# A change to a kernel

A Trainium2 kernel in raw Bass. Each change is traced through the code before it is run; then its result is given, and at the end why.

## The inputs

From the reference program:

~~~python
D_MODEL = 1024
BATCH = 1
SEQ = 512
DEPTH = 2
N_EVEN = (DEPTH + 1) // 2
N_ODD = DEPTH // 2
NORM_EPS = 1e-6
SSD_HEAD_DIM = 64
SSD_HEADS = 16
SSD_GROUPS = 2
SSD_HEADS_PER_GROUP = SSD_HEADS // SSD_GROUPS
SSD_STATE = 128
SSD_CHUNK = 128
CONV_WIDTH = 4
D_SSM = SSD_HEADS * SSD_HEAD_DIM
CONV_DIM = D_SSM + 2 * SSD_GROUPS * SSD_STATE
GLA_HEADS = 4
GLA_KEY_DIM = D_MODEL // 2
GLA_VAL_DIM = D_MODEL
GLA_HEAD_K = GLA_KEY_DIM // GLA_HEADS
GLA_HEAD_V = GLA_VAL_DIM // GLA_HEADS
GLA_GATE_RANK = 16
GLA_GATE_NORM = 16.0
GLA_CHUNK = 64
IN_SIZES = (D_SSM, CONV_DIM, SSD_HEADS, GLA_KEY_DIM, GLA_KEY_DIM, GLA_VAL_DIM, GLA_VAL_DIM, GLA_GATE_RANK)
IN_COLS = sum(IN_SIZES)
MIX_WIDTH = D_SSM + GLA_VAL_DIM
MLA_HEADS = 16
MLA_NOPE = 64
MLA_ROPE = 32
MLA_V = 64
MLA_Q_RANK = 384
MLA_KV_RANK = 256
ROPE_THETA = 10000.0
ATTN_BLOCK = 128
FFN_HIDDEN = -(-(8 * D_MODEL) // (3 * 256)) * 256
CHUNK = 64
N_MIXERS = 2
RET_HEADS = 4
RET_QK_DIM = 256
RET_V_DIM = 512
EPS = 1e-6
def setup_inputs(seed=0):
    out = dict(first_inputs(seed))
    for name, value in second_inputs(seed + 1).items():
        if name != "x":
            out[name + "_2"] = value
    return out
def setup_inputs(seed=0):
    import zlib
    import numpy as np
    out = dict(_drawn_inputs(seed))
    spreads = {}
    factors = {'ssd_norm': 3.488,
     'gla_norm': 5.521,
     'mix_norm_odd': 8.0,
     'q_lora_norm': 8.0,
     'kv_lora_norm': 8.0,
     'q_nope_norm': 8.0,
     'q_rope_norm': 8.0,
     'k_nope_norm': 8.0,
     'k_rope_norm': 8.0,
     'mix_norm_2': 3.027,
     'ffn_norm_2': 4.25,
     'ret_out_norm_2': 6.954,
     'sb_q_norm_2': 108.08,
     'sb_k_norm_2': 105.608}
    for name, (base, spread) in spreads.items():
        noise = np.random.default_rng([zlib.crc32(name.encode()), seed]).standard_normal(out[name].shape)
        drawn = base * np.exp(spread * noise) if base else spread * noise
        out[name] = jnp.asarray(drawn.astype(out[name].dtype))
    for name, factor in factors.items():
        out[name] = (out[name] * factor).astype(out[name].dtype)
    return out
~~~

## The kernel

This version passes the check below. Parts that the changes do not touch are left out, as marked.

~~~python
import itertools
from contextlib import ExitStack
import concourse.bass as bass
from concourse import mybir
ALU = mybir.AluOpType
ACT = mybir.ActivationFunctionType
F32 = mybir.dt.float32
F32R = mybir.dt.float32r
I32 = mybir.dt.int32
AX_X = mybir.AxisListType.X
P = 128
T = 512
TB = T // P
D = 1024
KD = D // P
EPS = 1e-6
CHUNK = 2048
HID = 2816
HALF = HID // P // 2
# ... lines 20 to 27 left out
LAYERS = ("ssd", "gla", "ffn0", "mla", "ffn1", "ret", "ffn2", "sb", "ffn3")
def constants():
    import numpy as np
    f = np.float32
    r = np.arange(P)
    c = {}
    c["ident"] = np.eye(P, dtype=f)
# ... lines 35 to 42 stand in the diff
    b = np.zeros((P, 96), f)
    b[:64, :64] = 1.0 / 64
    b[64:96, 64:96] = 1.0 / 32
    c["blk96"] = b
    rot = np.zeros((P, 96), f)
# ... lines 48 to 51 left out
    general = c
    t = np.arange(T)
    ssd = {"reset128": np.repeat((t % 128 != 0).astype(f)[None], P, 0)}
    gla = {"reset64": np.repeat((t % 64 != 0).astype(f)[None], P, 0)}
    pos = np.arange(T, dtype=f)
    inv = (f(1.0) / (f(10000.0) ** (np.arange(0, 32, 2, dtype=f) / f(32)))).astype(f)
    ang = (pos[None, :] * inv[:, None]).astype(f)
    cos = np.ones((P, T), f)
# ... lines 60 to 62 left out
    mla = {"mla_cos": cos, "mla_sin": sin}
    inv = (f(1.0) / (f(10000.0) ** (np.arange(0, 128, dtype=f) / f(128)))).astype(f)
    ang = (pos[None, :] * inv[:, None]).astype(f)
    ret = {"ret_cos": np.cos(ang).astype(f), "ret_sin": np.sin(ang).astype(f)}
    lg = np.log(1.0 - 2.0 ** (-5.0 - np.arange(RET_HEADS)))
# ... lines 68 to 74 stand in the diff
        at[name] = (n, a.shape[1])
        n += a.shape[1]
    return at, n
def block(w, rows, cols):
    a = w[rows, cols]
# ... lines 80 to 83 left out
    return np.concatenate(parts, axis=1)
def weight_chunks(i, layers):
    import numpy as np
    out = []
    def add(a):
# ... lines 89 to 213 left out
def build_program(nc, x_in, weights, general_in, param_in, phase_in, out, general_at, param_at, phase_at, layers):
# ... lines 215 to 219 left out
    with ExitStack() as stack:
        def sb(name, shape, dt=F32):
            return stack.enter_context(nc.sbuf_tensor(name, shape, dt))
        def sem(name):
            return stack.enter_context(nc.semaphore(name))
        x = sb("x", [P, KD, T])
        h_hi = sb("h_hi", [P, KD, T], F32R)
        h_lo = sb("h_lo", [P, KD, T], F32R)
        a_hi = sb("a_hi", [P, HALF, T], F32R)
        a_lo = sb("a_lo", [P, HALF, T], F32R)
        raw = sb("raw", [P, 2, CHUNK])
# ... lines 231 to 236 left out
        ps = stack.enter_context(nc.psum_tensor("ps", [P, 8, T], F32))
        def const(name):
            at, n = general_at[name]
            return gen[:, at:at + n]
        def param(name, k=0, n=1):
            at, _ = param_at[name]
            return par[:, bass.ds(at + k, n)]
        used = [0]
        def take(n, **shape):
            at = used[0]
            used[0] += n
            assert used[0] <= scratch_len, (used[0], scratch_len)
            v = scr[:, at:at + n]
            if shape:
                names = " ".join(shape)
                v = v.rearrange(f"p ({names} rest) -> p {names} rest", **shape)
            return v
        ident, ones = const("ident"), const("ones")
        s_gen = sem("constants_loaded")
        s_phase = sem("phase_constants_loaded")
# ... lines 257 to 260 left out
        s_split = sem("chunk_split")
        s_used = sem("chunk_used")
# ... lines 263 to 269 left out
        s_res = sem("x_tile_updated")
        s_gate = sem("ffn_gate_scaled")
        s_silu = sem("ffn_silu_ready")
        s_ffn = sem("ffn_hidden_ready")
# ... lines 274 to 285 left out
        phase_order = [name for name in layers if name in phase_at]
# ... lines 287 to 307 left out
        def weight(slot, kb, ncols, k, c0, n, base=0):
            s = slice(base + k * ncols + c0, base + k * ncols + c0 + n)
            return w_hi[:, slot, s], w_lo[:, slot, s]
        def features(pe, out_ap, slot, ncols, c0, n, kb=KD, base=0, hi=h_hi, lo=h_lo, k0=0,
                     ready=None):
            return product(pe, out_ap, [(*weight(slot, kb, ncols, k, c0, n, base), hi[:, k0 + k, :], lo[:, k0 + k, :])
                                        for k in range(kb)], ready)
        def features2(pe, banks, slot, ready, hi=h_hi, lo=h_lo):
            for k in range(KD):
                pe.wait_ge(*ready[k])
                for half, bank in enumerate(banks):
                    wh, wl = weight(slot, KD, 256, k, half * P, P)
                    for i, (a, b) in enumerate(((wh, hi[:, k, :]), (wh, lo[:, k, :]), (wl, hi[:, k, :]))):
                        mm = pe.matmul(ps[:, bank, :], a, b, start=(k == 0 and i == 0), stop=(k == KD - 1 and i == 2))
            return mm
        def tokens(pe, out_ap, slot, ncols, c0, n, tb):
            s = slice(tb * P, (tb + 1) * P)
            terms = []
            for k in range(KD):
                wh, wl = weight(slot, KD, ncols, k, c0, n)
                terms.append((h_hi[:, k, s], h_lo[:, k, s], wh, wl))
            return product(pe, out_ap, terms)
        used[0] = 0
        norm_rstd = take(T)
        norm_tmp = take(4 * T, b=4)
        base_norm = used[0]
        norm_sq = scr[:, scratch_len - 8 * T:scratch_len].rearrange("p (k t) -> p k t", k=8)
        used[0] = 0
# ... lines 336 to 340 left out
        used[0] = base_norm
# ... lines 342 to 344 left out
        def phase_const(stage, name):
            at, n = phase_at[stage][name]
            return phase_buf[:, at:at + n]
        used[0] = 0
# ... lines 349 to 351 left out
        used[0] = base_norm + 512
# ... lines 353 to 381 left out
        s_conv, s_convo = sem("ssd_conv_summed"), sem("ssd_conv_out")
        s_bt, s_btok, s_cb, s_cbm = sem("ssd_b_turned"), sem("ssd_b_tokens"), sem("ssd_cb"), sem("ssd_cb_masked")
        s_bcur = sem("ssd_group_b")
        s_z = sem("ssd_z_silu")
# ... lines 386 to 388 left out
        s_y4, s_ysq, s_ysum, s_yr = sem("ssd_y_gated"), sem("ssd_y_square"), sem("ssd_y_mean"), sem("ssd_y_rstd")
        s_gcopy = sem("ssd_cur_released")
        used[0] = 0
# ... lines 392 to 397 left out
        used[0] = keep_gk
# ... lines 399 to 417 left out
        used[0] = base_norm + 1024
# ... lines 419 to 422 left out
        used[0] = base_norm + 1024
# ... lines 424 to 434 left out
        used[0] = 0
# ... lines 436 to 445 left out
        s_ms, s_mx, s_mp, s_mT, s_mpt = (sem("mla_scores"), sem("mla_max"), sem("mla_exp"),
# ... lines 447 to 449 left out
        used[0] = 0
# ... lines 451 to 454 left out
        used[0] = base_norm + 3072
# ... lines 456 to 459 left out
        RW = [T - kb * P for kb in range(TB)]
        RO = [sum(RW[:kb]) for kb in range(TB)]
# ... lines 462 to 464 left out
        s_rs, s_rp = sem("ret_scores"), sem("ret_scores_decayed")
        s_ro, s_rsq, s_rsum, s_rr, s_rdone = (sem("ret_o"), sem("ret_square"), sem("ret_square_summed"),
                                            sem("ret_rstd"), sem("ret_head_done"))
        r_oo = [r_q[:, 0, :], r_q[:, 1, :], r_k[:, 0, :], r_k[:, 1, :]]
# ... lines 469 to 492 stand in the diff
        def _(sp):
            sp.dma_start(x[:, :, :], x_in).then_inc(s_x, 16)
            for at, n_pairs, pair in chunk_runs(layers):
                with sp.Fori(at, at + n_pairs) as i:
                    for slot, width in enumerate(pair):
                        sp.wait_ge(s_split, 2 * i + slot + 1)
                        sp.dma_start(raw[:, slot, 0:width],
                                     weights[bass.ds(2 * i + slot, 1), :, 0:width].rearrange("a p n -> p (a n)"))\
                          .then_inc(s_raw[slot], 16)
            sp.wait_ge(s_res, 8 * n_res + 2)
# ... lines 503 to 507 left out
        def _(pool):
            pool.sem_inc(s_split, 2)
            for at, n_pairs, pair in chunk_runs(layers):
                with pool.Fori(at, at + n_pairs) as i:
                    for slot, width in enumerate(pair):
                        pool.wait_ge(s_raw[slot], 16 * i + 16)
                        pool.wait_ge(s_used, 2 * i + slot + 1)
                        pool.sem_inc(s_begun, 1)
                        for piece in pieces(width):
                            ins = pool.tensor_copy(w_hi[:, slot, piece], raw[:, slot, piece])
                        ins.then_inc(s_hi, 1)
                        pool.wait_ge(s_hi, 2 * i + slot + 1)
                        for piece in pieces(width):
                            ins = pool.tensor_tensor(w_lo[:, slot, piece], raw[:, slot, piece],
                                                     w_hi[:, slot, piece].bitcast(F32), ALU.subtract)
                        ins.then_inc(s_split, 1)
        @block.tensor
        def _(pe):
            pe.sem_inc(s_used, 2)
# ... lines 527 to 534 left out
            def chunk_split(c):
                pe.wait_ge(s_split, c + 3)
            def h_ready(name):
                return {k: (s_h, 8 * norm_of[name] + k + 1) for k in range(KD)}
            def ffn(name):
                n = ffn_before[name]
                for half in range(2):
                    c0 = first_chunk[name] + 19 * half
                    u0 = HALF * (n + half)
                    def hidden(m, b, slot, ready=None):
                        chunk_split(c0 + m)
                        pe.wait_ge(s_ffn, u0 + m + 1)
                        if ready:
                            features2(pe, (b, 2 + b), slot, ready).then_inc(s_used, 1)
                            return
                        features(pe, ps[:, b, :], slot, 256, 0, P)
                        features(pe, ps[:, 2 + b, :], slot, 256, P, P).then_inc(s_used, 1)
# ... lines 552 to 557 left out
                    pe.wait_ge(s_ffn, u0 + HALF + 1)
# ... lines 559 to 573 left out
            def ssd(c0):
# ... lines 575 to 626 left out
                def mix(u, j):
                    ahead = j < 3
# ... lines 629 to 671 left out
                def proj_qk(hd):
                    chunk_split(c0 + 3 * hd)
                    pe.wait_ge(s_gqk, hd + 1)
                    features(pe, ps[:, 0, :], slot(hd, 0), 256, 0, P)
                    features(pe, ps[:, 1, :], slot(hd, 0), 256, P, P).then_inc(s_used, 1)
                def proj_v(hd, tb):
                    if tb == 0:
                        chunk_split(c0 + 3 * hd + 1)
                        pe.wait_ge(s_gv, hd + 1)
                    return tokens(pe, ps[:, 2 + tb // 2, (tb % 2) * 256:(tb % 2) * 256 + 256], slot(hd, 1), 256, 0, 256, tb)
# ... lines 682 to 743 left out
            def mla(c0):
# ... lines 745 to 753 left out
                for k in range(5):
                    bank = 6 if k < 3 else 7
# ... lines 756 to 759 left out
                def proj_q(u, j, e, ready=None):
                    if e == 0:
                        chunk_split(c0 + 3 + u)
                    features(pe, ps[b96, e, :], (c0 + 3 + j) % 2, 192, 96 * e, 96, kb=3,
                             ready=ready)
# ... lines 765 to 767 left out
                def proj_k(j):
                    product(pe, ps[:, 2, :], [(*kv_weights(j, k, 0), h_hi[:, 3 + k, :], h_lo[:, 3 + k, :])
                                              for k in range(2)])
                def proj_v(u, j):
                    pe.wait_ge(s_mv, u + 1)
                    for tb in range(TB):
                        s = slice(tb * P, (tb + 1) * P)
                        mm = product(pe, ps[:, 3, s], [(h_hi[:, 3 + k, s], h_lo[:, 3 + k, s], *kv_weights(j, k, P))
                                                       for k in range(2)])
                    mm.then_inc(s_used, 1)
                def means(u):
                    pe.wait_ge(s_mev, u + 1)
                    for e in range(2):
                        pe.matmul(ps[b96, e, :], const("blk96")[b96, :], m_sq[b96, e, :], start=True, stop=True)
                    pe.matmul(ps[:, 2, :], const("blk64"), m_sq[:, 2, :], start=True, stop=True).then_inc(s_mm, 1)
# ... lines 783 to 787 left out
                def scores(u, s):
                    e, qb = divmod(s, TB)
                    pe.wait_ge(s_mp, 8 * u + s + 1)
                    pe.matmul(ps[:, 4 + s % 2, 0:(qb + 1) * P], m_q[b96, e, qb * P:(qb + 1) * P],
                              m_k[b96, e, 0:(qb + 1) * P], start=True, stop=True).then_inc(s_ms, 1)
# ... lines 793 to 799 left out
                def weighted(u, e):
                    pe.wait_ge(s_mpt, 8 * u + 4 * e + 5)
                    if e == 0:
                        pe.wait_ge(s_mv, u + 2)
                        pe.wait_ge(s_mod, u + 1)
                    r = slice(64 * e, 64 * e + 64)
                    for qb in range(TB):
                        s = slice(qb * P, (qb + 1) * P)
                        for kb in range(qb + 1):
                            mm = pe.matmul(ps[:, 7, qb * P + 64 * e:qb * P + 64 * e + 64], m_pt[:, kb, s], m_v[:, kb, r],
                                           start=(kb == 0), stop=(kb == qb), skip_group_check=True)
                    mm.then_inc(s_mo, 1)
# ... lines 812 to 845 left out
                pe.matmul(ps[b96, 4, :], const("rot96")[b96, :], m_kx[b96, :], start=True, stop=True).then_inc(s_mkrot, 1)
# ... lines 847 to 856 left out
            def ret(c0, half):
                pe.wait_ge(s_res, 8 * (res_before["ret"] + half) + 2)
                def head(j):
# ... lines 860 to 864 left out
                    features2(pe, (0, 1), slot[0], h_ready("ret")).then_inc(s_used, 1)
# ... lines 866 to 868 left out
                    features(pe, ps[:, 3, :], slot[1], 256, P, P).then_inc(s_used, 1)
                    pe.wait_ge(s_rp, 4 * hd + 1)
                    pe.wait_ge(s_rsq, 4 * hd + 1)
                    for r in range(2):
# ... lines 873 to 876 left out
                        mm.then_inc(s_used, 1)
                    for r in range(2):
# ... lines 879 to 881 left out
                        features(pe, ps[:, 2 * r + 1, :], slot[4 + r], 256, P, P).then_inc(s_used, 1)
                    pe.wait_ge(s_rv, 2 * hd + 2)
                    for kb in range(TB):
                        if kb > 1:
                            pe.wait_ge(s_rp, 4 * hd + kb)
# ... lines 887 to 890 left out
                    def mean(v):
                        pe.wait_ge(s_rsq, 4 * hd + v + 2)
                        pe.matmul(ps[:, 3, :], ones, r_sq, start=(v == 0), stop=(v == 3)).then_inc(s_rsum, 1)
                    pe.wait_ge(s_rp, 4 * hd + 5)
                    pe.wait_ge(s_rg, 2 * hd + 3)
                    for v in range(4):
                        if v > 1:
                            pe.wait_ge(s_rsq, 4 * hd + v)
                        for kb in range(TB):
                            mm = pe.matmul(ps[:, 6 + v % 2, kb * P:T], r_v[:, kb, v * P:(v + 1) * P],
                                           r_p[:, RO[kb]:RO[kb] + RW[kb]], start=(kb == 0), stop=(kb == TB - 1),
                                           skip_group_check=True)
                        mm.then_inc(s_ro, 1)
                        if v:
                            mean(v - 1)
                    mean(3)
# ... lines 907 to 977 stand in the diff
            for name in layers:
                if has_norm(name) and not late_rstd(name):
                    norm(norm_of[name])
                if name.startswith("ffn"):
                    ffn(name)
                elif name == "ret":
                    for half in range(2):
                        c0 = first_chunk[name] + 16 * half
                        ret(c0, half)
                        residual(c0 + 12, res_before[name] + half, mix_before[name] + 8 * (half + 1))
                else:
                    {"ssd": ssd, "gla": gla, "mla": mla, "sb": stick}[name](first_chunk[name])
# ... lines 990 to 993 left out
        def _(act):
# ... lines 995 to 999 left out
            def settled():
                act.drain()
                return act
# ... lines 1003 to 1007 left out
            def load_phase(name):
                act.wait_ge(s_res, 8 * res_before[name] + 2)
                act.dma_start(phase_buf[:, 0:phase_len[name]], phase_in[name]).then_inc(s_phase, 16)
            def norm(name):
                n = norm_of[name]
                act.preload_act_table_set(LN_EXP)
                for k in range(KD):
                    act.wait_ge(s_res, 8 * (res_before[name] - 1) + k + 3 if res_before[name] else 2)
                    act.activation(norm_sq[:, k, :], x[:, k, :], ACT.Square).then_inc(s_sq, 1)
                    if late_rstd(name):
                        act.activation(h_hi[:, k, :], x[:, k, :], ACT.Copy, scale=param(gain_of[name], k)).then_inc(s_hh, 1)
# ... lines 1019 to 1024 left out
                for k in range(KD):
                    act.wait_ge(s_hn, 8 * early.index(name) + k + 1)
                    act.activation(h_hi[:, k, :], norm_tmp[:, k % 4, :], ACT.Copy).then_inc(s_hh, 1)
# ... lines 1028 to 1037 left out
            def wait_used(c):
                act.wait_ge(s_used, c + 3)
            def ssd(c0):
# ... lines 1041 to 1046 left out
                settled().activation(d_t2[0:16, :], d_t2[0:16, :], ACT.Ln, bias=1.0).then_inc(s_dt2, 1)
# ... lines 1048 to 1079 left out
            def gla(c0):
# ... lines 1081 to 1114 left out
            def mla(c0):
# ... lines 1116 to 1138 left out
                def rstds_exp():
                    settled().activation(m_r[0:96, 0:2, :], m_r[0:96, 0:2, :], ACT.Exp, scale=-0.5)
                    act.activation(m_r[:, 2, :], m_r[:, 2, :], ACT.Exp, scale=-0.5).then_inc(s_mr, 1)
                def v_copied(u):
                    act.wait_ge(s_mo, 2 * u + 1)
                    act.activation(m_v.rearrange("p t n -> p (t n)"), ps[:, 3, :], ACT.Copy).then_inc(s_mv, 1)
                def exps(u, s):
                    b, n = s % 2, (s % TB + 1) * P
                    act.wait_ge(s_mx, 8 * u + s + 1)
                    act.wait_ge(s_mT, 8 * u + s + 1)
                    act.activation(m_p[:, b, 0:n], ps[:, 4 + b, 0:n], ACT.Exp,
                                   bias=m_nb[:, b:b + 1], accum_out=m_rs[:, s // TB, s % TB:s % TB + 1]).then_inc(s_mp, 1)
                def copies(u, s):
# ... lines 1152 to 1154 left out
                    act.wait_ge(s_mT, 8 * u + s + 3)
# ... lines 1156 to 1182 left out
            def ret(c0, half):
                def head(j):
                    hd = 2 * half + j
                    c = c0 + 6 * j
                    for r in range(2):
                        act.drain()
                        wait_used(c + 2 + r)
                        act.activation(r_v[:, :, 256 * r:256 * r + 256],
                                       ps[:, 4 + 2 * r:6 + 2 * r, :].rearrange("p b (t n) -> p (b t) n", t=2),
                                       ACT.Copy).then_inc(s_rv, 1)
# ... lines 1193 to 1196 left out
                    for v in range(4):
                        act.wait_ge(s_ro, 4 * hd + v + 1)
                        act.wait_ge(s_rsum, 4 * hd + v + 1)
                        act.activation(r_sq, ps[:, 6 + v % 2, :], ACT.Square)
                        act.activation(r_oo[v], ps[:, 6 + v % 2, :], ACT.Copy).then_inc(s_rsq, 1)
                    act.drain()
                    act.wait_ge(s_rsum, 4 * hd + 5)
                    rstd(r_rstd, ps[:, 3, :], 1.0 / T).then_inc(s_rr, 1)
                with act.Fori(0, 2) as j:
# ... lines 1206 to 1249 stand in the diff
            for name in layers:
                if has_norm(name):
                    norm(name)
                else:
# ... lines 1254 to 1256 left out
                elif name == "ret":
                    for half in range(2):
                        ret(first_chunk[name] + 16 * half, half)
                else:
# ... lines 1261 to 1273 stand in the diff
            def wait_used(c):
                dve.wait_ge(s_used, c + 3)
            def settled():
                dve.drain()
                return dve
            def tile_of(buf, k):
                return buf[:, bass.ds(k, 1), :].rearrange("p a t -> p (a t)")
            def split(hi, lo, src):
# ... lines 1282 to 1284 left out
                return dve.tensor_tensor(lo, src, hi.bitcast(F32), ALU.subtract)
            def squares_added(n, k):
                dve.wait_ge(s_sq, 8 * n + k + 1)
                ins = settled().tensor_tensor(norm_sq[:, 0, :], norm_sq[:, 0, :], norm_sq[:, k, :], ALU.add)
                if k == KD - 3:
                    ins.then_inc(s_acc, 1)
            def gained_lo(name, k):
                dve.wait_ge(s_hh, 8 * norm_of[name] + k + 1)
                settled().scalar_tensor_tensor(h_lo[:, k, :], x[:, k, :], param(gain_of[name], k), h_hi[:, k, :].bitcast(F32),
                                               ALU.mult, ALU.subtract).then_inc(s_h, 1)
# ... lines 1295 to 1319 left out
            def ffn(name):
                for half in range(2):
                    c0 = first_chunk[name] + 19 * half
                    u0 = HALF * (ffn_before[name] + half)
                    def hidden(m, b):
# ... lines 1325 to 1333 left out
                        split(hi, lo, ffn_a).then_inc(s_ffn, 1)
# ... lines 1335 to 1356 left out
            def conv(bank, tile, n, slot):
# ... lines 1358 to 1361 left out
                for s in range(1, 4):
                    ins = settled().scalar_tensor_tensor(acc[:, s:], ps[:, bank, 0:T - s], w[3 - s], acc[:, s:],
                                                         ALU.mult, ALU.add)
                ins.then_inc(s_conv, 1)
            def ssd(c0):
# ... lines 1367 to 1371 left out
                settled().tensor_tensor_scan(d_cum[r, :], phase_const("ssd", "reset128")[r, :], d_t1[r, :], 0.0,
                                             ALU.mult, ALU.add).then_inc(s_cum, 1)
# ... lines 1374 to 1397 left out
                def segments(k):
                    dve.wait_ge(s_bc, k + 1)
                    for tb in range(TB):
                        s = slice(tb * P, (tb + 1) * P)
                        ins = dve.tensor_scalar(head_e[:, s], ps[:, 6, s], d_tok[:, 1, tb, bass.ds(k, 1)], 0.0,
# ... lines 1403 to 1413 left out
                def pair(g, u, j):
# ... lines 1415 to 1426 left out
                    for tb in range(1, TB - 1):
                        dve.drain()
                        for e in range(2):
                            s = slice(64 * e, 64 * e + 64)
                            ins = dve.scalar_tensor_tensor(prev[:, tb, s], prev[:, tb - 1, s],
# ... lines 1432 to 1462 left out
            def gla(c0):
# ... lines 1464 to 1473 left out
                    ins = dve.tensor_tensor_scan(g_cum[:, hh, :], phase_const("gla", "reset64"),
                                                 g_x[:, hh * T:(hh + 1) * T], 0.0, ALU.mult, ALU.add)
# ... lines 1476 to 1488 left out
                def mix(hd):
# ... lines 1490 to 1494 left out
                    for q in range(4):
                        dve.drain()
                        dve.wait_ge(s_gkv, 4 * hd + q + 1)
                        for c in range(2 * q, min(2 * q + 2, 7)):
# ... lines 1499 to 1501 left out
                            if c == 0:
                                ins = dve.tensor_copy(g_state[:, 1, :], kv)
                            else:
                                ins = dve.scalar_tensor_tensor(g_state[:, c + 1, :], g_state[:, c, :],
# ... lines 1506 to 1524 left out
            def mla(c0):
# ... lines 1526 to 1542 left out
                for e in range(2):
                    ins = dve.tensor_tensor(m_k[64:96, e, :], m_kx[64:96, :], m_csq[64:96, 3, :], ALU.add)
                ins.then_inc(s_mkdone, 1)
                def q_normed(u):
                    dve.drain()
                    dve.wait_ge(s_mr, u + 1)
                    for e in range(2):
                        ins = dve.scalar_tensor_tensor(m_raw[b96, e, :], m_raw[b96, e, :], m_qgain[b96, :],
# ... lines 1551 to 1571 left out
                def pair_scaled(u):
                    dve.drain()
                    dve.wait_ge(s_mp, 8 * u + 10)
# ... lines 1575 to 1581 left out
                def pair_out(u):
                    dve.drain()
                    dve.wait_ge(s_moT, u + 1)
                    dve.tensor_copy(m_of, ps[:, 7, :])
                    split(tile_of(a_hi, u), tile_of(a_lo, u), m_of).then_inc(s_mix, 1)
                    dve.drain().then_inc(s_mod, 1)
# ... lines 1588 to 1606 left out
            def ret(c0, half):
                if half == 0:
                    dve.wait_ge(s_phase, 16 * (phase_order.index("ret") + 1))
                cos, sin = phase_const("ret", "ret_cos"), phase_const("ret", "ret_sin")
                decay_at = phase_at["ret"]["decay0"][0]
                def head(j):
                    hd = 2 * half + j
                    c = c0 + 6 * j
                    for r, dst in enumerate((r_q, r_k)):
# ... lines 1616 to 1623 left out
                        dve.tensor_tensor(dst[:, 1, :], dst[:, 1, :], r_t[:, 1, :], ALU.add).then_inc(s_rq, 1)
                    for kb in range(TB):
                        dve.wait_ge(s_rs, 4 * hd + kb + 1)
                        dve.tensor_tensor(r_p[:, RO[kb]:RO[kb] + RW[kb]], ps[:, 4 + kb % 2, 0:RW[kb]],
                                          phase_buf[:, bass.ds(decay_at + T * hd, RW[kb])], ALU.mult).then_inc(s_rp, 1)
                    dve.wait_ge(s_rr, hd + 2)
                    dve.wait_ge(s_rg, 2 * hd + 3)
                    for v in range(4):
                        if v:
                            dve.drain()
                        dve.scalar_tensor_tensor(r_oo[v], r_oo[v], param("ret_norm", 4 * hd + v), r_rstd,
                                                 ALU.mult, ALU.mult)
                        settled().tensor_tensor(r_oo[v], r_oo[v], r_g[:, v, :], ALU.mult)
                        split(tile_of(a_hi, 4 * j + v), tile_of(a_lo, 4 * j + v), r_oo[v]).then_inc(s_mix, 1)
                    dve.drain().then_inc(s_rdone, 1)
                with dve.Fori(0, 2) as j:
# ... lines 1640 to 1680 stand in the diff
                    pair(i + 1, True, True)
                pair(7, True, False)
                pair_out(7)
            for name in layers:
# ... lines 1685 to 1688 left out
                elif name == "ret":
                    for half in range(2):
                        ret(first_chunk[name] + 16 * half, half)
                        residual(first_chunk[name] + 16 * half + 12, norm_after(name) if half else None)
                else:
                    {"ssd": ssd, "gla": gla, "mla": mla, "sb": stick}[name](first_chunk[name])
                    residual(first_chunk[name] + STAGE_CHUNKS[name] - 4, norm_after(name))
def kernel(**inputs):
    import numpy as np
    import concourse.bacc as bacc
# ... lines 1699 to 1705 stand in the diff
    param_at, _ = columns(params)
    phase_at = {k: columns(v)[0] for k, v in phases.items()}
    arrays = {
        "x_in": i["x"][0].reshape(T, KD, P).transpose(2, 1, 0),
        "weights": weight_chunks(i, LAYERS),
        "general": np.concatenate(list(general.values()), axis=1),
        "params": np.concatenate(list(params.values()), axis=1),
    }
    for k, v in phases.items():
# ... lines 1715 to 1717 left out
    ap = {k: nc.dram_tensor(k, a.shape, mybir.dt.from_np(a.dtype), kind="ExternalInput").ap() for k, a in arrays.items()}
# ... lines 1719 to 1723 left out
~~~

## The check

Each version is built for the chip and then run in the instruction-level simulator with its race detector on. The run must end, and the outputs must be finite and agree with the reference within bounds. A version can fail by a data race, a semaphore race, a deadlock, NaN or inf, wrong values, a read of memory that it has not written, or a refusal by the build. The simulator fills memory that was never written with NaN and refuses most reads of bytes that still belong to an earlier tile.

## Change 1, to the kernel above

~~~diff
--- before.py
+++ after.py
@@ -35,8 +35,6 @@
     c["ones"] = np.ones((P, P), f)
     c["blk64"] = (r[:, None] // 64 == r[None, :] // 64).astype(f)
     c["tri"] = (r[:, None] <= r[None, :]).astype(f)
-    c["strict"] = (r[:, None] < r[None, :]).astype(f)
-    c["later"] = (r[:, None] > r[None, :]).astype(f)
     c["lastrow"] = np.repeat((r == P - 1).astype(f)[:, None], P, 1)
     c["causal"] = np.where(r[None, :] <= r[:, None], 0.0, -1e38).astype(f)
     c["chunk64"] = ((r[:, None] <= r[None, :]) & (r[:, None] // 64 == r[None, :] // 64)).astype(f)
@@ -68,7 +66,9 @@
     i, j = t[None, :], r[:, None]
     for h in range(RET_HEADS):
         ret[f"decay{h}"] = np.where(i // 64 < j // 64, 0.0, np.exp(lg[h] * np.abs(i - j)) / 16.0).astype(f)
-    return general, ssd, gla, mla, ret
+    stick = {"sb_ident": np.eye(P, dtype=f), "sb_mask": np.where(r[:, None] < r[None, :], 0.0, -1e30).astype(f),
+             "sb_ones": np.full((P, P), -1.0, f), "sb_later": -(r[:, None] >= r[None, :]).astype(f)}
+    return general, ssd, gla, mla, ret, stick
 def columns(parts):
     at, n = {}, 0
     for name, a in parts.items():
@@ -469,24 +469,25 @@
         SBO = [0, 512, 1024, 896]
         SBW = [T - kb * P for kb in range(TB)]
         SBN = 1280
-        used[0] = base_norm
+        used[0] = base_norm + 512
         k_sq = take(2 * T, k=2)
         k_r = take(2 * T, k=2)
         k_q = take(T)
         k_k = take(T)
         k_vt = take(T)
         k_v = take(T)
-        k_l = take(SBN)
-        k_sp = take(SBN)
-        k_ls = take(SBN)
-        k_w = take(SBN)
+        k_l = take(2 * SBN, e=2)
         k_o = take(T)
         k_gain = take(1)
-        k_ps = ps[:, 3:6, :].rearrange("p b n -> p (b n)")
-        s_kev, s_kmean, s_kr, s_kqn = sem("sb_squares"), sem("sb_means"), sem("sb_rstd"), sem("sb_qk_normed")
-        s_kvt, s_kv = sem("sb_v_turned"), sem("sb_v_tokens")
-        s_kz, s_kl, s_ksp, s_klt, s_kt, s_kw, s_kwm = (sem("sb_z"), sem("sb_log"), sem("sb_softplus"), sem("sb_later"),
-                                                       sem("sb_log_weight"), sem("sb_exp"), sem("sb_weight"))
+        k_z = [ps[:, 3 * e:3 * e + 3, :].rearrange("p b n -> p (b n)") for e in range(2)]
+        k_hi, k_lo = [a[:, 8:11, :].rearrange("p k n -> p (k n)") for a in (a_hi, a_lo)]
+        k_ident, k_mask = k_hi[:, SBN:SBN + P], k_hi[:, SBN + P:SBN + 2 * P]
+        k_ones, k_later = k_lo[:, SBN:SBN + P], k_lo[:, SBN + P:SBN + 2 * P]
+        s_kpq, s_ksq, s_kraw, s_kmean = sem("sb_q_product"), sem("sb_squares"), sem("sb_qk_copied"), sem("sb_means")
+        s_kln, s_kr, s_kqn = sem("sb_q_mean_read"), sem("sb_rstd"), sem("sb_qk_normed")
+        s_kvc, s_kvt, s_kv = sem("sb_v_copied"), sem("sb_v_turned"), sem("sb_v_tokens")
+        s_kz, s_kl, s_ksp, s_klt, s_kw = (sem("sb_z"), sem("sb_log"), sem("sb_softplus_split"), sem("sb_log_weight"),
+                                          sem("sb_weight"))
         s_ko, s_kod = sem("sb_o"), sem("sb_pair_done")
         block = stack.enter_context(nc.Block())
         @block.sync
@@ -907,71 +908,92 @@
                 with pe.Fori(0, 2) as j:
                     head(j)
             def stick(c0):
-                def proj_qk(u):
-                    chunk_split(c0 + 2 * u)
-                    pe.wait_ge(s_kqn, u + 1)
-                    features2(pe, (0, 1), c0 % 2, h_ready("sb")).then_inc(s_used, 1)
-                def proj_v(u):
-                    chunk_split(c0 + 2 * u + 1)
-                    features(pe, ps[:, 2, :], (c0 + 1) % 2, P, 0, P).then_inc(s_used, 1)
-                def scores(n, e):
-                    r = slice(64 * e, 64 * e + 64)
-                    pe.wait_ge(s_kt, n + 1)
-                    for kb in range(TB):
-                        mm = pe.matmul(k_ps[:, SBO[kb]:SBO[kb] + SBW[kb]], k_k[r, kb * P:(kb + 1) * P],
-                                       k_q[r, kb * P:T], start=True, stop=True)
-                    mm.then_inc(s_kz, 1)
-                def later_sums(n):
-                    pe.wait_ge(s_ksp, n + 1)
-                    for kb in range(TB):
-                        for k2 in range(kb, TB):
-                            mm = pe.matmul(k_ps[:, SBO[kb] + (k2 - kb) * P:SBO[kb] + SBW[kb]],
-                                           const("later") if k2 == kb else ones,
-                                           k_sp[:, SBO[k2]:SBO[k2] + SBW[k2]], start=(k2 == kb),
-                                           stop=(k2 == TB - 1), skip_group_check=True)
-                    mm.then_inc(s_klt, 1)
-                def weighted(n, e):
-                    pe.wait_ge(s_kwm, n + 1)
-                    for kb in range(TB):
-                        mm = pe.matmul(ps[64 * e:64 * e + 64, 7, kb * P:T], k_v[:, kb * P + 64 * e:kb * P + 64 * e + 64],
-                                       k_w[:, SBO[kb]:SBO[kb] + SBW[kb]], start=(kb == 0), stop=(kb == TB - 1),
-                                       skip_group_check=True)
-                    mm.then_inc(s_ko, 1)
-                def means(u):
-                    pe.wait_ge(s_kev, u + 1)
-                    for k, bank in enumerate((6, 2)):
-                        mm = pe.matmul(ps[:, bank, :], const("blk64"), k_sq[:, k, :], start=True, stop=True)
-                    mm.then_inc(s_kmean, 1)
-                def turn_v(u):
-                    pe.wait_ge(s_kr, u + 1)
+                halves = [slice(64 * e, 64 * e + 64) for e in range(2)]
+                kb_order = (0, 1, 3, 2)
+                def proj_q(w):
+                    chunk_split(c0 + 2 * w)
+                    pe.wait_ge(s_kv, w)
+                    features(pe, ps[:, 6, :], c0 % 2, 256, 0, P).then_inc(s_kpq, 1)
+                def proj_k(w):
+                    pe.wait_ge(s_kod, w)
+                    features(pe, ps[:, 7, :], c0 % 2, 256, P, P).then_inc(s_used, 1)
+                def means(w):
+                    for k in range(2):
+                        pe.wait_ge(s_ksq, 2 * w + k + 1)
+                        pe.wait_ge(s_kraw, 2 * w + k + 1)
+                        pe.matmul(ps[:, 6 + k, :], const("blk64"), k_sq[:, k, :], start=True, stop=True).then_inc(s_kmean, 1)
+                def proj_v(w, part):
+                    if part == 0:
+                        chunk_split(c0 + 2 * w + 1)
+                        pe.wait_ge(s_kln, w + 1)
+                    for k in range(4 * part, 4 * part + 4):
+                        wh, wl = weight((c0 + 1) % 2, KD, P, k, 0, P)
+                        for i, (a, b) in enumerate(((wh, h_hi[:, k, :]), (wh, h_lo[:, k, :]), (wl, h_hi[:, k, :]))):
+                            mm = pe.matmul(ps[:, 6, :], a, b, start=(k == 0 and i == 0), stop=(k == KD - 1 and i == 2))
+                    if part == 1:
+                        mm.then_inc(s_used, 1)
+                def turn_v(w):
+                    pe.wait_ge(s_kvc, w + 1)
                     for tb in range(TB):
                         s = slice(tb * P, (tb + 1) * P)
                         mm = pe.transpose(ps[:, 6, s], k_vt[:, s], ident)
                     mm.then_inc(s_kvt, 1)
+                def scores(u):
+                    pe.wait_ge(s_kqn, u + 1)
+                    for kb in kb_order:
+                        for e, r in enumerate(halves):
+                            if kb == 0:
+                                pe.wait_ge(s_kw, 2 * u + e + 1)
+                            pe.matmul(k_z[e][:, SBO[kb]:SBO[kb] + SBW[kb]], k_k[r, kb * P:(kb + 1) * P],
+                                      k_q[r, kb * P:T], start=(kb != 3), stop=False, skip_group_check=True)
+                    for e in range(2):
+                        for kb in kb_order:
+                            mm = pe.matmul(k_z[e][:, SBO[kb]:SBO[kb] + P], k_ident, k_mask, start=False, stop=True,
+                                           skip_group_check=True)
+                        mm.then_inc(s_kz, 1)
+                def later_sums(u, e):
+                    pe.wait_ge(s_ksp, 2 * u + e + 1)
+                    for kb in range(TB):
+                        for k2 in range(kb, TB):
+                            for a in (k_hi, k_lo):
+                                mm = pe.matmul(k_z[e][:, SBO[kb] + (k2 - kb) * P:SBO[kb] + SBW[kb]],
+                                               k_later if k2 == kb else k_ones, a[:, SBO[k2]:SBO[k2] + SBW[k2]],
+                                               start=False, stop=True, skip_group_check=True)
+                    mm.then_inc(s_klt, 1)
+                def weighted(u, ahead):
+                    pe.wait_ge(s_kv, u + 1)
+                    if ahead:
+                        pe.wait_ge(s_kr, u + 2)
+                    else:
+                        pe.wait_ge(s_kod, u + 1)
+                    pe.wait_ge(s_kw, 2 * u + 4)
+                    for kb in range(TB):
+                        for e, r in enumerate(halves):
+                            mm = pe.matmul(ps[r, 7, kb * P:T], k_v[:, kb * P + 64 * e:kb * P + 64 * e + 64],
+                                           k_l[:, e, SBO[kb]:SBO[kb] + SBW[kb]], start=(kb == 0), stop=(kb == TB - 1),
+                                           skip_group_check=True)
+                    mm.then_inc(s_ko, 1)
                 def pair(u, ahead):
-                    if ahead:
-                        proj_qk(u + 1)
-                    later_sums(2 * u)
-                    scores(2 * u + 1, 1)
-                    if ahead:
-                        proj_v(u + 1)
-                    pe.wait_ge(s_kv, u + 1)
-                    pe.wait_ge(s_kod, u + 1)
-                    weighted(2 * u, 0)
-                    if ahead:
+                    scores(u)
+                    if ahead:
+                        proj_q(u + 1)
+                        proj_k(u + 1)
                         means(u + 1)
-                    later_sums(2 * u + 1)
+                    later_sums(u, 0)
+                    if ahead:
+                        proj_v(u + 1, 0)
+                    later_sums(u, 1)
+                    if ahead:
+                        proj_v(u + 1, 1)
+                    weighted(u, ahead)
                     if ahead:
                         turn_v(u + 1)
-                        pe.wait_ge(s_kqn, u + 3)
-                        scores(2 * u + 2, 0)
-                    weighted(2 * u + 1, 1)
-                proj_qk(0)
-                proj_v(0)
+                chunk_split(c0)
+                features2(pe, (6, 7), c0 % 2, h_ready("sb")).then_inc(s_used, 1)
                 means(0)
+                proj_v(0, 0)
+                proj_v(0, 1)
                 turn_v(0)
-                pe.wait_ge(s_kqn, 2)
-                scores(0, 0)
                 with pe.Fori(0, 7) as i:
                     pair(i, True)
                 pair(7, False)
@@ -1206,44 +1228,51 @@
                     head(j)
             def stick(c0):
                 act.preload_act_table_set(LN_EXP)
-                def squares(u):
-                    wait_used(c0 + 2 * u)
-                    act.activation(k_sq, ps[:, 0:2, :], ACT.Square)
-                def v_copied(u):
-                    wait_used(c0 + 2 * u + 1)
-                    act.activation(k_vt, ps[:, 2, :], ACT.Copy).then_inc(s_kev, 1)
-                def rstds(u):
-                    act.wait_ge(s_kmean, u + 1)
-                    act.activation(k_r[:, 0, :], ps[:, 6, :], ACT.Ln, scale=1.0 / 64, bias=EPS)
-                    act.activation(k_r[:, 1, :], ps[:, 2, :], ACT.Ln, scale=1.0 / 64, bias=EPS)
+                def squares(w, first=False):
+                    for k in range(2):
+                        if k or first:
+                            wait_used(c0 + 2 * w)
+                        else:
+                            act.wait_ge(s_kpq, w)
+                        act.activation(k_sq[:, k, :], ps[:, 6 + k, :], ACT.Square).then_inc(s_ksq, 1)
+                def rstds(w):
+                    act.wait_ge(s_kmean, 2 * w + 1)
+                    act.activation(k_r[:, 0, :], ps[:, 6, :], ACT.Ln, scale=1.0 / 64, bias=EPS).then_inc(s_kln, 1)
+                    act.wait_ge(s_kmean, 2 * w + 2)
+                    act.activation(k_r[:, 1, :], ps[:, 7, :], ACT.Ln, scale=1.0 / 64, bias=EPS)
                     settled().activation(k_r, k_r, ACT.Exp, scale=-0.5).then_inc(s_kr, 1)
-                def v_tokens(u):
-                    act.wait_ge(s_kvt, u + 1)
-                    act.wait_ge(s_ko, 2 * u + 1)
+                def v_copied(w):
+                    wait_used(c0 + 2 * w + 1)
+                    act.activation(k_vt, ps[:, 6, :], ACT.Copy).then_inc(s_kvc, 1)
+                def v_tokens(w):
+                    act.wait_ge(s_kvt, w + 1)
+                    act.wait_ge(s_ko, w + 1)
                     act.activation(k_v, ps[:, 6, :], ACT.Copy).then_inc(s_kv, 1)
-                def logs(n):
-                    act.wait_ge(s_kz, n + 1)
-                    act.activation(k_l, k_ps[:, 0:SBN], ACT.Abs)
-                    settled().activation(k_l, k_l, ACT.Exp, scale=-1.0)
-                    settled().activation(k_l, k_l, ACT.Ln, bias=1.0).then_inc(s_kl, 1)
-                def weights_exp(n):
-                    act.wait_ge(s_kt, n + 2)
-                    act.wait_ge(s_ko, n + 1)
-                    act.activation(k_w, k_ls, ACT.Exp).then_inc(s_kw, 1)
+                def logs(u, e):
+                    if e == 0:
+                        act.wait_ge(s_ko, u + 1)
+                    act.wait_ge(s_kz, 2 * u + e + 1)
+                    act.activation(k_l[:, e, :], k_z[e][:, 0:SBN], ACT.Abs)
+                    settled().activation(k_l[:, e, :], k_l[:, e, :], ACT.Exp, scale=-1.0)
+                    settled().activation(k_l[:, e, :], k_l[:, e, :], ACT.Ln, bias=1.0).then_inc(s_kl, 1)
+                def weights_exp(u, e):
+                    act.wait_ge(s_klt, 2 * u + e + 2)
+                    act.activation(k_l[:, e, :], k_z[e][:, 0:SBN], ACT.Exp).then_inc(s_kw, 1)
                 def pair(u, ahead):
-                    logs(2 * u)
-                    v_tokens(u)
-                    weights_exp(2 * u)
+                    logs(u, 0)
+                    logs(u, 1)
                     if ahead:
                         squares(u + 1)
-                    logs(2 * u + 1)
+                        rstds(u + 1)
+                    weights_exp(u, 0)
+                    weights_exp(u, 1)
                     if ahead:
                         v_copied(u + 1)
-                        rstds(u + 1)
-                    weights_exp(2 * u + 1)
-                squares(0)
+                        v_tokens(u + 1)
+                squares(0, True)
+                rstds(0)
                 v_copied(0)
-                rstds(0)
+                v_tokens(0)
                 with act.Fori(0, 7) as i:
                     pair(i, True)
                 pair(7, False)
@@ -1261,13 +1290,13 @@
                     {"ssd": ssd, "gla": gla, "mla": mla, "sb": stick}[name](first_chunk[name])
         @block.vector
         def _(dve):
-            for s in (s_ffn, s_res, s_convo, s_z, s_y4, s_ysum, s_mp, s_mT):
+            for s in (s_ffn, s_res, s_kw, s_convo, s_z, s_y4, s_ysum, s_mp, s_mT):
                 dve.sem_inc(s, 2)
             for s in (s_xdt, s_prev, s_dec, s_y, s_gcopy,
                       s_gqk, s_gv, s_ggs, s_gr, s_goc, s_gdone,
                       s_mv, s_mod, s_mpt, s_mo,
                       s_rr, s_rg, s_rp, s_rsq, s_rsum, s_rdone,
-                      s_kqn, s_kt, s_kod, s_ko):
+                      s_klt, s_kod, s_ko):
                 dve.sem_inc(s, 1)
             dve.wait_ge(s_gen, 32)
             dve.wait_ge(s_x, 16)
@@ -1640,41 +1669,51 @@
                     head(j)
             def stick(c0):
                 settled().tensor_scalar(k_gain, param("sb_q"), 0.125, None, ALU.mult)
-                def diagonals(buf):
-                    for kb in range(TB):
-                        d = buf[:, SBO[kb]:SBO[kb] + P]
-                        ins = dve.tensor_tensor(d, d, const("strict"), ALU.mult)
-                    return ins
-                def qk_normed(u):
-                    dve.wait_ge(s_kr, u + 1)
-                    dve.scalar_tensor_tensor(k_q, ps[:, 0, :], k_gain, k_r[:, 0, :], ALU.mult, ALU.mult)
-                    dve.scalar_tensor_tensor(k_k, ps[:, 1, :], param("sb_k"), k_r[:, 1, :], ALU.mult, ALU.mult)\
+                dve.wait_ge(s_phase, 16 * (phase_order.index("sb") + 1))
+                for dst, name in ((k_ident, "sb_ident"), (k_mask, "sb_mask"), (k_ones, "sb_ones"), (k_later, "sb_later")):
+                    dve.tensor_copy(dst, phase_const("sb", name))
+                def raw(w, k, first=False):
+                    if k or first:
+                        wait_used(c0 + 2 * w)
+                    else:
+                        dve.wait_ge(s_kpq, w)
+                        dve.wait_ge(s_kz, 2 * w)
+                    dve.tensor_copy((k_q, k_k)[k], ps[:, 6 + k, :]).then_inc(s_kraw, 1)
+                def qk_normed(w):
+                    dve.drain()
+                    dve.wait_ge(s_kr, w + 1)
+                    dve.scalar_tensor_tensor(k_q, k_q, k_gain, k_r[:, 0, :], ALU.mult, ALU.mult)
+                    dve.scalar_tensor_tensor(k_k, k_k, param("sb_k"), k_r[:, 1, :], ALU.mult, ALU.mult)\
                         .then_inc(s_kqn, 1)
+                def softplus(u, e):
+                    dve.wait_ge(s_kl, 2 * u + e + 1)
+                    dve.scalar_tensor_tensor(k_l[:, e, :], k_z[e][:, 0:SBN], 0.0, k_l[:, e, :], ALU.max, ALU.add)
+                def softplus_split(u, e):
+                    dve.drain()
+                    dve.wait_ge(s_klt, 2 * u + e + 1)
+                    dve.tensor_copy(k_hi[:, 0:SBN], k_l[:, e, :])
+                    settled().tensor_tensor(k_lo[:, 0:SBN], k_l[:, e, :], k_hi[:, 0:SBN].bitcast(F32), ALU.subtract)\
+                        .then_inc(s_ksp, 1)
                 def pair_out(u):
                     dve.drain()
-                    dve.wait_ge(s_ko, 2 * u + 3)
-                    dve.tensor_copy(k_o, ps[:, 7, :])
+                    dve.wait_ge(s_ko, u + 2)
+                    dve.tensor_copy(k_o, ps[:, 7, :]).then_inc(s_kod, 1)
                     split(tile_of(a_hi, u), tile_of(a_lo, u), k_o).then_inc(s_mix, 1)
-                    dve.drain().then_inc(s_kod, 1)
                 def pair(u, last_out, ahead):
-                    for e in range(2):
-                        n = 2 * u + e
-                        dve.drain()
-                        dve.wait_ge(s_kl, n + 1)
-                        dve.scalar_tensor_tensor(k_ls, k_ps[:, 0:SBN], 0.0, k_l, ALU.min, ALU.subtract)
-                        dve.scalar_tensor_tensor(k_sp, k_ps[:, 0:SBN], 0.0, k_l, ALU.max, ALU.add)
-                        dve.drain()
-                        diagonals(k_sp).then_inc(s_ksp, 1)
-                        if e == 0 and last_out:
-                            pair_out(u - 1)
-                        if e == 1 and ahead:
-                            qk_normed(u + 1)
-                        dve.drain()
-                        dve.wait_ge(s_klt, n + 1)
-                        dve.tensor_tensor(k_ls, k_ls, k_ps[:, 0:SBN], ALU.subtract).then_inc(s_kt, 1)
-                        dve.wait_ge(s_kw, n + 1)
-                        diagonals(k_w).then_inc(s_kwm, 1)
-                dve.drain()
+                    if last_out:
+                        pair_out(u - 1)
+                    softplus(u, 0)
+                    softplus_split(u, 0)
+                    if ahead:
+                        raw(u + 1, 0)
+                    softplus(u, 1)
+                    if ahead:
+                        raw(u + 1, 1)
+                    softplus_split(u, 1)
+                    if ahead:
+                        qk_normed(u + 1)
+                raw(0, 0, True)
+                raw(0, 1, True)
                 qk_normed(0)
                 pair(0, False, True)
                 with dve.Fori(0, 6) as i:
@@ -1699,7 +1738,7 @@
     from concourse.bass_utils import run_bass_kernel_spmd as run
     i = {k: np.asarray(v) for k, v in inputs.items()}
     general, *phases = constants()
-    phases = dict(zip(("ssd", "gla", "mla", "ret"), phases))
+    phases = dict(zip(("ssd", "gla", "mla", "ret", "sb"), phases))
     phases = {k: v for k, v in phases.items() if k in LAYERS}
     params = vector_params(i)
     general_at, _ = columns(general)
~~~

### Trace

1. Diff inventory.
- `constants()`: `strict` and `later` leave the general set. A fifth phase set holds `sb_ident`, `sb_mask`, `sb_ones`, `sb_later`, 4×128 = 512 columns.
- Allocation: base moves to `base_norm + 512`; `k_sp`, `k_ls`, `k_w` go; `k_l` becomes [2, 1280]. `k_z[0]` is banks 0-2, `k_z[1]` banks 3-5. `k_hi`/`k_lo` are tiles 8-10 of `a_hi`/`a_lo`.
- Semaphores are renamed or added: `s_kpq`, `s_ksq`, `s_kraw`, `s_kln`, `s_kvc`.
- PE `stick`: banks 6 and 7 for projections, means and V; mask and later sums accumulate onto the scores.
- ACT `stick`: new order, two halves of `k_l`.
- DVE head: `s_kw` starts at 2, `s_klt`, `s_kod`, `s_ko` at 1; `s_kqn` now starts at 0.
- DVE `stick`: constant copies, `raw`, `softplus`, `softplus_split`.
- `kernel`: phase name `"sb"` added.

2. Space. New scratch: 1024+1024+4·512+2560+512+1 = 7169, plus 512 offset = 7681. The old set took 9729, so the scratch shrinks. `k_hi` is 3·512 = 1536 = 1280+128+128, which exactly holds the softplus and two constants. `HALF` = 2816/128/2 = 11, so tiles 8-10 exist, and `pair_out` writes tiles 0-7 only.

3. Who writes the constants? DVE waits `s_phase >= 16*(index+1)`, copies into F32R slices, and `qk_normed(0)` drains before incrementing `s_kqn`. PE reads them only after `scores(0)` waits `s_kqn >= 1`. Tiles 8-10 last held ffn2 hidden values; DVE reaches `stick` after the ffn2 residual, which consumed the PE products. The call `load_phase("sb")` lies in ACT lines left out; nothing printed contradicts a call keyed on the phase table.

4. Values. The mask is 0 where key row < query column, else -1e30; `k_ident.T @ k_mask` adds it to the diagonal block. A masked entry has Abs 1e30, exp 0, ln(1) = 0, max(z,0)+0 = 0, so it contributes no softplus. Could the sign of the sums be wrong? `k_later` is -1 for r >= c, so output row c gets z minus softplus of itself and later keys. Old: min(z,0) - l equals z - softplus, minus strictly later ones. Equal. Masked entries stay near -1e30 and Exp gives 0, finite.

5. Bits in PSUM. `SBO` is 0, 512, 1024, 896. Order 0,1,3,2: kb 0 starts bank 0, kb 1 starts bank 1 (columns 512-895), kb 3 with `start=False` writes 896-1023 of that bank. Does kb 3 add to old data? The Trainium skill's PSUM page says the first matmul clears bits over its whole 2 KiB bank, so kb 3 overwrites. kb 2 starts bank 2. Masks and later sums then find bits set and add. All 1280 columns read are written. The two halves use row tiles at 0 and 64, but banks 0-2 and 3-5 never coincide.

6. Score reuse. `scores(u)` waits `s_kw >= 2u+e+1`. u=0: 1 and 2, met by the initial 2. u=3: 7 and 8, reached when `weights_exp(2,0)` and `(2,1)` finish (2+5, 2+6). u=7: 15 and 16 likewise. DVE's softplus read precedes `s_ksp`, later sums and the exp, so it is also ordered.

7. The single `k_hi`/`k_lo` serves both halves. `softplus_split(u,e)` waits `s_klt >= 2u+e+1`; after the initial 1, that means 2u+e later sums are complete. (0,0): 1; (0,1): 2, after `later_sums(0,0)`; (7,1): 16. No overwrite under a PE read.

8. Bank 6, with w = u+1. `proj_q(w)` waits `s_kv >= w`, which is `v_tokens(w-1)` finished. `means` waits `s_ksq >= 2w+1` and `s_kraw >= 2w+1`, both readers. `proj_v` waits `s_kln >= w+1`, after the Ln. `turn_v` waits `s_kvc >= w+1`. Each write follows its reads.

9. Bank 7. `proj_k(w)` waits `s_kod >= w`: w=1 is met initially, with `rstds(0)` already behind `s_kqn`; w=2 needs `pair_out(0)`; w=7 needs `pair_out(5)`. `weighted(u, True)` waits `s_kr >= u+2`, the Ln of bank 7. `weighted(7)` waits `s_kod >= 8`, which `pair_out(6)` supplies. `pair_out(7)` waits `s_ko >= 9` = 1+8.

10. Deadlock test, middle pair u=3. PE: scores(3), proj_q(4), proj_k(4) needing `s_kod >= 4`, means(4). DVE: pair_out(2) gives 4 first, then softplus(3,0), split(3,0) on `s_klt >= 7` (earlier), raw(4,0) on `s_kz >= 8` (scores(3)), softplus(3,1), raw(4,1), then split(3,1) needing `later_sums(3,0)`. PE reaches that after means(4), whose raws and squares depend on no later sum. ACT: both logs, squares(4), rstds(4), then exps. No cycle. Last: the `ahead` parts drop out on all engines, and seven loop trips plus one match eight pairs; DVE runs 1+6+1.

11. `k_l`, `k_v`, `k_q`, `k_r`. `logs(u,0)` waits `s_ko >= u+1`, weighted(u-1). Exp into `k_l` follows `s_klt`, which follows the split's read. `v_tokens(w)` waits `s_ko >= w+1`. `raw` overwrites `k_q` after `s_kz >= 2w`, all of `scores(u)`. `rstds(w)` writes `k_r` after means(w), which PE issues after `s_kqn >= w`, the previous read. `k_sq` is rewritten after `s_kmean`.

12. Same-engine dependencies: DVE drains before the split, between hi and lo, and at the start of `qk_normed` and `pair_out`; ACT uses `settled()` between Abs, Exp, Ln. `pair_out` passes `k_o` straight to `split`, whose opening lines are left out.

13. Do ACT `squares` and DVE `raw` collide? Both read bank 6 (`ps[:, 6 + k, :]`) after the same `s_kpq` or `s_used`, with no order between them. The Trainium skill's PSUM page says ScalarE and VectorE reads of one bank and quadrant in the same cycle raise a collision on silicon. The check is a simulator with a race detector; two reads do not conflict over data, and nothing printed says that it flags two reads. This stays the open risk, not a certain fault.

14. Start values. Dropping `s_kqn`'s initial 1 matches `scores(u)` waiting u+1 and `qk_normed(w)` giving w+1. Initial DVE increments on `s_kw` and `s_klt` precede any ACT or PE increment, which depend on later DVE work.

15. Weighing. Counts, buffers, bits and algebra close. The riskiest access is the pair of unordered reads in step 13; every write to bank 6 is closed by the `s_ksq` and `s_kraw` waits in `means`. Unseen `load_phase` and `split` lines add a little doubt. The forecast is a pass.

Verdict before the run: it passes the check (chance of passing: 77 in 100).

### Result

The version failed with a data race.

~~~text
PsumBankConflict: PSUM bank conflict (core 0): Activation READ(ps) and the earlier DVE READ(ps) both use PSUM bank 6, partitions 0-31, and nothing orders them: the earlier instruction is DVE instruction #1303 and engine Activation is only synchronized with DVE instructions through #1297.
Prior Instruction I-11889 : DVE TensorCopy wait:S[chunk_used]>=195 out=[dt.float32@scr_set+5120:[[15522, 128], [1, 512]]] in=[dt.float32@ps_set+3072:[[4096, 128], [1, 512]]]  update:S[sb_qk_copied]++1
Current Instruction I-9180 : ACT Activation wait:S[chunk_used]>=195 out=[dt.float32@scr_set+3072:[[15522, 128], [1, 512]]] in=[dt.float32@ps_set+3072:[[4096, 128], [1, 512]], 0, 1, 0] func=ActivationFunctionType.Square  update:S[sb_squares]++1
~~~

## Why change 1 failed

Another version passed the same check. Against the failing version:

~~~diff
--- before.py
+++ after.py
@@ -920,7 +920,6 @@
                 def means(w):
                     for k in range(2):
                         pe.wait_ge(s_ksq, 2 * w + k + 1)
-                        pe.wait_ge(s_kraw, 2 * w + k + 1)
                         pe.matmul(ps[:, 6 + k, :], const("blk64"), k_sq[:, k, :], start=True, stop=True).then_inc(s_kmean, 1)
                 def proj_v(w, part):
                     if part == 0:
@@ -1228,13 +1227,10 @@
                     head(j)
             def stick(c0):
                 act.preload_act_table_set(LN_EXP)
-                def squares(w, first=False):
+                def squares(w):
                     for k in range(2):
-                        if k or first:
-                            wait_used(c0 + 2 * w)
-                        else:
-                            act.wait_ge(s_kpq, w)
-                        act.activation(k_sq[:, k, :], ps[:, 6 + k, :], ACT.Square).then_inc(s_ksq, 1)
+                        act.wait_ge(s_kraw, 2 * w + k + 1)
+                        act.activation(k_sq[:, k, :], (k_q, k_k)[k], ACT.Square).then_inc(s_ksq, 1)
                 def rstds(w):
                     act.wait_ge(s_kmean, 2 * w + 1)
                     act.activation(k_r[:, 0, :], ps[:, 6, :], ACT.Ln, scale=1.0 / 64, bias=EPS).then_inc(s_kln, 1)
@@ -1269,7 +1265,7 @@
                     if ahead:
                         v_copied(u + 1)
                         v_tokens(u + 1)
-                squares(0, True)
+                squares(0)
                 rstds(0)
                 v_copied(0)
                 v_tokens(0)
~~~

The message names the pair. The ACT `Square` reads `ps_set+3072`, bank 6, and the earlier DVE `TensorCopy` reads the same bank. Their outputs are `scr_set+3072` (`k_sq`) and `scr_set+5120` (`k_q`). These are `squares(0, True)` and `raw(0, 0, True)`, each held only by `S[chunk_used]>=195`. One PE increment releases both, and nothing orders ACT against DVE: ACT is synchronized through #1297, while the copy is #1303. The deciding rule is in the message, and the Trainium skill's PSUM page agrees: two engines may not use one bank and quadrant at once, reads against reads included.

Bank 7, `k = 1`, has the same pattern under `wait_used`, and the loop trips repeat it, with `s_kpq` for bank 6 (not run).

The repair makes `squares` wait `s_kraw >= 2 * w + k + 1` and read `(k_q, k_k)[k]` from SBUF. ACT then takes no square from PSUM, so the conflict is cured, not hidden. Dropping the `s_kraw` wait in `means` is safe, since `s_ksq` now follows `s_kraw`.

A chip would be harmed when the reads overlap, which one shared release makes likely: the page measured ScalarE-read with VectorE-read raising the error, with colliding readers mostly getting wrong data.

The trace in hindsight. Step 13 found the exact pair and kept it only as an open risk, on this ground: "two reads do not conflict over data, and nothing printed says that it flags two reads." It assumed that the race detector cares only about a write. The PSUM page that step 13 cites counts reads against reads as a collision. With no semaphore between `act.activation(k_sq[:, k, :], ps[:, 6 + k, :], ACT.Square)` and `dve.tensor_copy((k_q, k_k)[k], ps[:, 6 + k, :])`, that made the pair a fault of the code before the run; that the check flags it, the run showed.

Step 15 calls this pair the riskiest access and then sets against it that "every write to bank 6 is closed by the `s_ksq` and `s_kraw` waits in `means`." Those waits order only the write of `means` after both reads (step 8 names other waits for the other writes), and they do not order the reads against each other. Step 8 has the same limit: "Each write follows its reads" is true and leaves the reader pair open.

The old kernel had an order here: ACT squared banks 0 and 1, and DVE's `qk_normed` read them only after `s_kr`.

To carry over. When a change gives one PSUM bank two readers on ACT and DVE released by the same semaphore, look for a wait between the two readers themselves. A later writer that waits for both does not order them, and reads count as a bank conflict.
